# A change to a kernel

A Trainium2 kernel in raw Bass. Each change is traced through the code before it is run; then its result is given, and at the end why.

## The inputs

From the reference program:

~~~python
D_MODEL = 1024
BATCH = 1
SEQ = 256
DEPTH = 1
PLE_DIM = 256
HEAD_DIM = 64
D_MIX = D_MODEL
SB_HEADS = D_MIX // 2 // HEAD_DIM
RET_HEADS = D_MIX // 2 // HEAD_DIM
SB_WIDTH = SB_HEADS * HEAD_DIM
RET_WIDTH = RET_HEADS * HEAD_DIM
D_IN = 3 * SB_WIDTH + 4 * RET_WIDTH
Q_BLOCK = 128
RET_CHUNK = 128
ROPE_BASE = 10000.0
N_EXPERTS = 32
TOP_K = 4
D_EXPERT = D_MODEL
SWIGLU_LIMIT = 7.0
SWIGLU_ALPHA = 1.702
MOE_BLOCK = 128
EPS = 1e-6
GRID_W = 64
N_Q_HEADS = 8
N_KV_HEADS = 2
Q_PER_KV = N_Q_HEADS // N_KV_HEADS
ATTN_WIDTH = N_Q_HEADS * HEAD_DIM
KV_WIDTH = N_KV_HEADS * HEAD_DIM
ROPE_THETA = 10000.0
AXIAL_DIM = HEAD_DIM // 2
SSD_D_INNER = D_MODEL
SSD_HEADDIM = 64
SSD_HEADS = SSD_D_INNER // SSD_HEADDIM
SSD_GROUPS = 2
SSD_HEADS_PER_GROUP = SSD_HEADS // SSD_GROUPS
SSD_STATE = 128
CONV_K = 5
CHUNK = 128
CONV_CH = SSD_D_INNER + 2 * SSD_GROUPS * SSD_STATE
N_BRANCH = 2
D_FF = ((8 * D_MODEL // 3 + 255) // 256) * 256
D_IN_PROJ = sum(IN_SPLITS)
def setup_inputs(seed=0):
    out = dict(first_inputs(seed))
    for name, value in second_inputs(seed + 1).items():
        if name != "x":
            out[name + "_2"] = value
    return out
def setup_inputs(seed=0):
    import zlib
    import numpy as np
    out = dict(_drawn_inputs(seed))
    spreads = {}
    factors = {'sb_q_gain': 2.984,
     'b_up_gate': 4.549,
     'b_down': 5.169,
     'g_ple_norm': 8.0,
     'q_norm_2': 8.0,
     'k_norm_2': 8.0,
     'conv_b_2': 2.752}
    for name, (base, spread) in spreads.items():
        noise = np.random.default_rng([zlib.crc32(name.encode()), seed]).standard_normal(out[name].shape)
        drawn = base * np.exp(spread * noise) if base else spread * noise
        out[name] = __import__('jax').numpy.asarray(drawn.astype(out[name].dtype))
    for name, factor in factors.items():
        out[name] = (out[name] * factor).astype(out[name].dtype)
    return out
~~~

## The kernel

This version passes the check below. Parts that the changes do not touch are left out, as marked.

~~~python
from contextlib import ExitStack
import numpy as np
import concourse.bass as bass
from concourse import mybir
F32 = mybir.dt.float32
F32R = mybir.dt.float32r
I32 = mybir.dt.int32
U32 = mybir.dt.uint32
ALU = mybir.AluOpType
ACT = mybir.ActivationFunctionType
AX = mybir.AxisListType
P = 128
T = 256
NTB = T // P
D = 1024
KC = D // P
HD = 64
NH = 8
NSEG = 7
SEG_ORDER = (3, 4, 0, 1, 2, 5, 6)
E = 32
TOPK = 4
CAP = 64
PASSES = T // CAP
GROUP = 4
# ... lines 26 to 30 left out
SLOT = 2048
RING = 12
RAW = 8
BUF = 4
EXPERT_SLOT = (4, 6, 0, 2, 8, 10)
UPS = 4
PER_EXPERT = 6
# ... lines 38 to 40 left out
SSDH = 16
C_ID = 0
C_EPS = P
# ... lines 44 to 46 left out
C_NEG = C_EARLY + 5 * P
C_DM = C_NEG + P
# ... lines 49 to 54 left out
V_MIX, V_FFN, V_PLE, V_SSD, V_N1, V_N2 = (i * KC for i in range(6))
# ... lines 56 to 73 stand in the diff
PI2_C = float(2 * np.pi - PI2_A - np.float64(np.float32(2 * np.pi - PI2_A)))
# ... lines 75 to 89 left out
        at = C_DM + h * 2 * P
# ... lines 91 to 96 left out
    half = HD // 2
# ... lines 98 to 108 left out
def build_program(nc, a, out):
    w_in, w_out, w_up, w_down_e = a["w_in"][0], a["w_out"][0], a["w_up_gate"][0], a["w_down"][0]
    w_in2 = a["w_in_2"][0]
    pieces, number = [], {}
    def piece(name, src, chunks, width):
        number[name] = len(pieces)
# ... lines 115 to 120 left out
        for half in range(2):
            piece(("in", g, half), w_in[half * 512:(half + 1) * 512, g * 512:(g + 1) * 512], 4, 512)
    for half in range(2):
# ... lines 124 to 126 left out
    before_experts = len(pieces)
# ... lines 128 to 130 left out
    column_groups("ple_gate", a["w_ple_gate"][0], 0, 2)
# ... lines 132 to 150 left out
    keys = sorted(number, key=number.get)
    def raw_slot(key):
        n = number[key]
        return n % RAW if n < late else (n - late + FIRST_LATE) % RAW
    def landed_by(key):
        s = raw_slot(key)
        before = sum(1 for k in keys if raw_slot(k) == s and number[k] <= number[key])
# ... lines 158 to 160 left out
    with ExitStack() as ctx:
        def sb(name, cols, dt=F32, parts=P):
            return ctx.enter_context(nc.sbuf_tensor(name, [parts, cols], dt))
        sems = {}
        def sem(name):
# ... lines 166 to 172 stand in the diff
                 "ov_onehot ov_gathered ov_x ov_glu ov_sig ov_h ov_hT_ps ov_hT ov_y pass_end "
                 "x2 pT_ps pT ple_gate x3 dtT dt_ps dt_abs dt_sp a_exp adt cum_ps cum_done kv_sb q_sb conv silu_c "
# ... lines 175 to 182 left out
        bc = sb("bc", NBC)
        arena = sb("arena", 22 * 1024)
        vecT = sb("vecT", NVEC)
        stat = sb("stat", 128)
# ... lines 187 to 190 left out
        PS = ctx.enter_context(nc.psum_tensor("PS", [P, 8, 512], F32))
# ... lines 192 to 195 left out
        def cc(at, n=P, parts=P):
            return cst[0:parts, at:at + n]
        pos_i = nc.alloc_sbuf_tensor_at("pos_i", [P, T], I32, offset=arena_byte + 4 * 13312)
        flag_i = nc.alloc_sbuf_tensor_at("flag_i", [1, 100], I32, offset=arena_byte + 4 * 13184)
        ident = cc(C_ID)
        def area(at, n, parts=P):
            return arena[0:parts, at:at + n]
        def t3(ap, b):
            return ap.rearrange("p (b n) -> p b n", b=b)
        def banks(b, n):
            return PS[:, b:b + n, :].rearrange("p b n -> p (b n)")
# ... lines 207 to 210 left out
        X = area(0, 2048)
        XN = area(2048, 2048)
        XNT = pair("XNT", 4096, 6144, 2048)
        PR = [area(8192 + 1024 * g, 1024) for g in range(NSEG)]
        QKT = [area(15360, 1024), area(16384, 1024), PR[3], PR[4]]
        YT = pair("YT", 17408, 8192, 2048)
        SBT = [area(19456 + 768 * j, 768) for j in range(4)]
# ... lines 218 to 221 left out
        TMP = area(2048, 1024)
# ... lines 223 to 225 left out
        XNH, XNL = pair("XNS", 8192, 10240, 2048)
# ... lines 227 to 232 stand in the diff
        SPT = area(18432, 256)
        OH4 = parts_at("OH4", arena_byte + 4 * 18688, 2 * GROUP * CAP)
        OH = area(12288, 256)
        OHG = area(19712, 256)
        SEL = parts_at("SEL", arena_byte + 4 * 19968, P)
# ... lines 238 to 243 left out
        PIN = area(20992, 512)
        PT = pair("PT", 21504, 22016, 512)
        SG = area(8192, 2048)
# ... lines 247 to 278 left out
        HIGH = [parts_at(f"w_high{i}", ring_byte + 4 * SLOT * (RAW + i), SLOT) for i in range(BUF)]
        LOW = [parts_at(f"w_low{i}", ring_byte + 4 * SLOT * i, SLOT) for i in range(RAW)]
        def slot(s):
            return ring[:, s * SLOT:(s + 1) * SLOT]
# ... lines 283 to 292 left out
            def link(ins):
                n[0] += 1
                ins.then_inc(sem(name), 1)
                eng.wait_ge(sem(name), n[0])
# ... lines 297 to 309 left out
        FILL = (0, 1, 2, 3)
# ... lines 311 to 322 stand in the diff
            def load(key):
                n = number[key]
                if n >= RAW:
                    sp.wait_ge(sem("w_used"), place[keys[n - RAW]] + 1)
                fetch(key)
            def fetch(key):
                src, chunks, width = pieces[number[key]]
                s = raw_slot(key)
                sp.dma_start(slot(s)[:, 0:chunks * width].rearrange("p (k n) -> p k n", k=chunks), src).then_inc(landed[s], 16)
            for tb in range(NTB):
                sp.dma_start(X[:, tb * D:(tb + 1) * D], a["x"][0, tb * P:(tb + 1) * P, :]).then_inc(sem(("x_in0", "x_in1")[tb]), 16)
# ... lines 334 to 350 stand in the diff
                if j < UPS:
                    src = w_up[e, j * 256:(j + 1) * 256, :].rearrange("(p k) n -> p (k n)", p=P)
                else:
                    src = w_down_e[e, (j - UPS) * 512:(j - UPS + 1) * 512, :].rearrange("(p k) n -> p (k n)", p=P)
                sp.dma_start(slots2(EXPERT_SLOT[j]), src).then_inc(landed[EXPERT_SLOT[j]], 16)
            def expert_loads(e, turn):
                for j in range(PER_EXPERT):
                    sp.wait_ge(sem("w_used"), turn * PER_EXPERT + (before_experts - PER_EXPERT + j + 1))
# ... lines 359 to 361 left out
                    sp.wait_ge(sem("w_used"), max(n for n in range(late) if n % RAW in (s, s + 1)) + 1)
                else:
                    sp.wait_ge(sem("w_used"), before_experts)
# ... lines 365 to 367 left out
            sp.wait_ge(sem("flags"), 1)
            any_more = sp.value_load(flag_i[0:1, 96:97])
# ... lines 370 to 375 left out
                            sp.wait_ge(sem("w_used"), (p * E + e) * PER_EXPERT + (before_experts + PER_EXPERT * (E + 1)))
                            sp.sem_inc(sem("pass_end"), 1)
                        with sp.Else():
                            sp.wait_ge(sem("w_used"), (p * E + e) * PER_EXPERT + (before_experts + PER_EXPERT * E))
# ... lines 380 to 384 left out
                    sp.wait_ge(sem("w_used"), before_experts + PER_EXPERT * (ROUNDS - 1) + j // 2 + 1)
# ... lines 386 to 388 left out
                    sp.wait_ge(sem("w_used"), before_experts + PER_EXPERT * (E - 1) + j + 1)
# ... lines 390 to 396 left out
            for tb in range(NTB):
                sp.wait_ge(sem("done"), tb + 1)
                sp.dma_start(out[0, tb * P:(tb + 1) * P, :], X[:, tb * D:(tb + 1) * D]).then_inc(sem("out_stored"), 16)
            sp.wait_ge(sem("out_stored"), 2 * 16)
        @block.tensor
# ... lines 402 to 407 stand in the diff
                return nc.tensor.matmul(out, lhs[1], rhs[0], start=False, stop=stop)
            def transposes(src, bank, sem_name, ready, base):
                for tb in range(NTB):
                    pe.wait_ge(sem(ready), base + tb + 1)
                    for c in range(KC):
                        ins = nc.tensor.transpose(PS[:, bank + c // 2, (c % 2) * 256 + tb * P:(c % 2) * 256 + (tb + 1) * P],
                                                  t3(src, 2)[:, tb, c * P:(c + 1) * P], ident)
                        if tb == 1 and c % 2:
                            ins.then_inc(sem(sem_name), 1)
            def half_transposes(src, bank, sem_name):
                for c in range(4):
                    for tb in range(NTB):
                        ins = nc.tensor.transpose(PS[:, bank + c // 2, (c % 2) * 256 + tb * P:(c % 2) * 256 + (tb + 1) * P],
                                                  t3(src, 2)[:, tb, c * P:(c + 1) * P], ident)
                ins.then_inc(sem(sem_name), 1)
# ... lines 423 to 428 stand in the diff
            def takes(name, base):
# ... lines 430 to 451 left out
                ins.then_inc(sem("w_used"), 1)
# ... lines 453 to 461 left out
                ins.then_inc(sem("w_used"), 1)
# ... lines 463 to 469 left out
                ins.then_inc(sem("w_used"), 1)
# ... lines 471 to 482 left out
                ins.then_inc(sem("w_used"), 1)
            pe.wait_ge(sem("consts"), 16)
            pe.wait_ge(sem("xn"), 1)
# ... lines 486 to 500 left out
            def sb_z(b):
                if b == 0:
                    pe.wait_ge(sem("qkT"), 4)
# ... lines 504 to 512 left out
                ins.then_inc(sem("sb_z"), 1)
            def sb_tail(b):
                pe.wait_ge(sem("sb_m"), b + 1)
                if b:
                    pe.wait_ge(sem("yt"), b)
# ... lines 518 to 522 left out
                ins.then_inc(sem("sb_tail"), 1)
            def sb_pv(b):
                pe.wait_ge(sem("sb_e"), b + 1)
# ... lines 526 to 530 left out
                ins.then_inc(sem("sb_pv"), 1)
            seg(3, 0)
# ... lines 533 to 541 stand in the diff
            half_transposes(PR[3], 4, "qkT_ps")
            half_transposes(SWP, 6, "qkT_ps")
            seg(0, 0), seg(0, 1)
            pe.wait_ge(sem("qk_scaled"), 2)
            pe.wait_ge(sem("qkT"), 1)
# ... lines 547 to 550 left out
            pe.wait_ge(sem("qkT"), 2)
            half_transposes(PR[0], 4, "qkT_ps")
            seg(2, 0)
# ... lines 554 to 560 stand in the diff
            for b, (g, half) in enumerate(((5, 1), (6, 0), (6, 1))):
                sb_tail(b)
# ... lines 563 to 585 left out
                    pe.wait_ge(sem("yt"), 4)
# ... lines 587 to 591 left out
            ins.then_inc(sem("ret_y"), 1)
# ... lines 593 to 608 left out
            narrow_rows("router", 3)
# ... lines 610 to 625 stand in the diff
                    ins = nc.tensor.matmul(PS[64 * half:64 * half + E, 7, tb * P:(tb + 1) * P], t3(gate_of[:, :], 2)[:, tb, 0:E], ident,
                                           start=True, stop=True)
            ins.then_inc(sem("gT_ps"), 1)
# ... lines 629 to 647 left out
            def up_bias():
                for k in range(2):
                    nc.tensor.matmul(PS[:, 4 + k, :], SEL, BUP[:, k * 512:(k + 1) * 512], start=True, stop=False,
                                     skip_group_check=True)
# ... lines 652 to 661 left out
                    ins.then_inc(sem("w_used"), 1)
# ... lines 663 to 676 left out
                    ins.then_inc(sem("w_used"), 1)
            def scatter(sig):
                for tb in range(NTB):
                    for n in range(2):
                        ins = nc.tensor.matmul(PS[:, 2 * tb + n, :], SPT[64 * n:64 * n + 64, tb * P:(tb + 1) * P],
                                               YS[64 * n:64 * n + 64, :], start=False, stop=False, skip_group_check=True)
                ins.then_inc(sem(sig), 1)
# ... lines 684 to 689 left out
            pe.wait_ge(sem("late_in"), LATE_IN)
            pe.wait_ge(sem("bias_low"), 2)
            with pe.Fori(0, NGROUP // 2) as i:
                for u in range(2 * GROUP):
# ... lines 694 to 703 left out
                    pe.wait_ge(sem("y_slots"), e + 1)
# ... lines 705 to 710 stand in the diff
                    pe.wait_ge(sem("sT_slots"), e + 1)
                    pe.wait_ge(sem("hT"), e + 1)
                    down(e)
# ... lines 714 to 724 stand in the diff
                        with pe.If(more > 0):
# ... lines 726 to 736 left out
# ... lines 737 to 743 stand in the diff
                            pe.sem_inc(sem("ov_gathered"), 2)
                            pe.sem_inc(sem("ov_hT_ps"), 1)
                            pe.sem_inc(sem("scattered"), 1)
# ... lines 747 to 755 stand in the diff
# ... lines 756 to 774 left out
            ins.then_inc(sem("w_used"), 1)
# ... lines 776 to 942 left out
                ins.then_inc(sem("w_used"), 1)
        @block.scalar
        def _(act):
            link, _n = chain(act, "act_step")
            eps = cc(C_EPS, 1)
            act.dma_start(cst[:, 0:C_EARLY], a["consts"][:, 0:C_EARLY]).then_inc(sem("consts"), 16)
            vec_rows = [(V_MIX, KC, a["g_mix_norm"][0].rearrange("(r n) -> r n", n=P)),
# ... lines 950 to 955 left out
# ... lines 956 to 961 stand in the diff
                    m = done_splits[0]
                    if m >= BUF:
                        act.wait_ge(sem("w_used"), place[keys[m - BUF]] + 1)
                    split(m)
                    done_splits[0] += 1
            def split(m):
                key = keys[m]
                act.wait_ge(landed[raw_slot(key)], landed_by(key))
# ... lines 970 to 988 stand in the diff
                                                   ACT.Copy, scale=vecT[:, gain + c:gain + c + 1])
                    ins.then_inc(sem("xnT_high"), 1)
            def head_sd(i, n):
                act.wait_ge(sem("head_sq"), i)
                nc.scalar.activation(stat[:, 32:32 + n], stat[:, 8:8 + n], ACT.Sqrt, scale=1.0 / HD, bias=eps).then_inc(sem("head_sd"), 1)
            def group_out(at):
                g = SEG_ORDER[at]
                split_to(2 * at + (4 if at < 5 else 3))
                act.wait_ge(sem("w_used"), place[("in", g, 1)] + 1)
                dst, func = (TMP, ACT.Square) if at < 4 else (PR[g], ACT.Silu if g == NSEG - 1 else ACT.Copy)
# ... lines 999 to 1007 stand in the diff
            nc.scalar.activation(COS, ANG, ACT.Sin, scale=0.5).then_inc(sem("trig"), 1)
# ... lines 1009 to 1012 left out
# ... lines 1013 to 1020 stand in the diff
            sb_softplus(0)
            for b in range(4):
                if b < 3:
                    split_to(11 + b)
                act.wait_ge(sem("sb_t"), b + 1)
                nc.scalar.activation(SBT[2 + b % 2], SBT[2 + b % 2], ACT.Exp).then_inc(sem("sb_e"), 1)
# ... lines 1027 to 1029 left out
                    group_out(5)
# ... lines 1031 to 1079 stand in the diff
                        more = act.value_load(flag_i[0:1, bass.ds(p * E + e, 1)])
# ... lines 1081 to 1096 left out
                act.wait_ge(sem("w_used"), before_experts + PER_EXPERT * ROUNDS)
                for m in range(late, late + BUF):
                    split(m)
            with act.Else():
                for m in range(late, late + BUF):
                    act.wait_ge(sem("w_used"), before_experts + PER_EXPERT * (E - 1) + EXPERT_SLOT.index((RAW + m % BUF) // 2 * 2) + 1)
# ... lines 1103 to 1116 stand in the diff
            act.dma_start(ROTT, a["consts"][:, C_ROT:C_ROT + 2 * T]).then_inc(sem("late_in"), 16)
# ... lines 1118 to 1124 left out
            act.wait_ge(sem("w_used"), place["dt"] + 1)
# ... lines 1126 to 1138 left out
            act.wait_ge(sem("w_used"), place[("q", 0, 1)] + 1)
            nc.scalar.activation(t3(SQ2[:, 0:1024], 2), PS[:, 0:2, :], ACT.Square).then_inc(sem("q_sb"), 1)
            split_to(number["kv"] + 3)
            act.wait_ge(sem("w_used"), place["kv"] + 1)
# ... lines 1143 to 1149 left out
                act.wait_ge(sem("w_used"), place[("gates", u, 1)] + 1)
# ... lines 1151 to 1180 left out
                    act.wait_ge(sem("w_used"), place[("z", g, 1)] + 1)
# ... lines 1182 to 1194 left out
            def post_norm(key, first_rows):
                split_to(number[key] + 2)
                load_table(ACT.Sqrt)
                for tb in range(NTB):
# ... lines 1199 to 1201 left out
                        act.wait_ge(sem("w_used"), place[key] + 1)
                    link(nc.scalar.activation(XN[:, tb * D:(tb + 1) * D], banks(4 + 2 * tb, 2), ACT.Square,
                                              accum_out=stat[:, tb:tb + 1]))
                    nc.scalar.activation(stat[:, 2 + tb:3 + tb], stat[:, tb:tb + 1], ACT.Sqrt, scale=1.0 / D,
                                         bias=eps).then_inc(sem("post_sd"), 1)
# ... lines 1207 to 1212 left out
                act.wait_ge(sem("w_used"), place[("gate", j)] + 1)
# ... lines 1214 to 1219 left out
        def _(dve):
# ... lines 1221 to 1223 left out
            def norm(i, src=X, dst=XN):
                for tb in range(NTB):
                    dve.wait_ge(sem("rms"), 2 * i + tb + 1)
                    link(V.reciprocal(stat[:, 6 + tb:7 + tb], stat[:, 2 + tb:3 + tb]))
# ... lines 1228 to 1235 stand in the diff
                        ins = stt(XNT[1][:, cols], PS[:, NORM_BANK[i] + b, (c % 2) * 256:(c % 2) * 256 + 256],
                                  vecT[:, gain + c:gain + c + 1], XNT[0][:, cols].bitcast(F32), ALU.mult, ALU.subtract)
                    ins.then_inc(sem("xnT"), 1)
# ... lines 1239 to 1260 left out
            norm(0)
            dve.wait_ge(sem("vecT_ps"), 1)
# ... lines 1263 to 1269 stand in the diff
            link(ts(TURN, ANG, TWO_PI_INV, ROUND, ALU.mult, ALU.add))
# ... lines 1271 to 1273 left out
            ts(ANG, ANG, PI_IN, -PI_IN, ALU.min, ALU.max).then_inc(sem("trig_r"), 1)
            dve.wait_ge(sem("trig"), 2)
# ... lines 1276 to 1296 left out
                dve.wait_ge(sem("qkT_ps"), 2 * n + 2)
# ... lines 1298 to 1300 left out
                tt(out, out, ROT, ALU.add).then_inc(sem("qkT"), 1)
# ... lines 1302 to 1312 left out
            dve.wait_ge(sem("qkT_ps"), 5)
            ts(QKT[0], banks(4, 2), gains1[:, 4:5], None, ALU.mult).then_inc(sem("qkT"), 1)
            dve.wait_ge(sem("qkT_ps"), 6)
            ts(QKT[1], banks(6, 2), gains1[:, 5:6], None, ALU.mult).then_inc(sem("qkT"), 1)
            z, tail = PS[:, 4:6, 0:384], PS[:, 6:8, 0:384]
            t0, t1 = (t3(x, 2) for x in SBT[:2])
# ... lines 1319 to 1321 left out
                low(YT[1][:, cols], PS[:, 6, 0:256], YT[0][:, cols]).then_inc(sem("yt"), 1)
            for b in range(4):
                t3_ = t3(SBT[2 + b % 2], 2)
                dve.wait_ge(sem("sb_l"), b + 1)
                stt(t1, z, 0.0, t0, ALU.max, ALU.add).then_inc(sem("sb_m"), 1)
                stt(t3_, z, 0.0, t0, ALU.min, ALU.subtract).then_inc(sem("sb_z_read"), 1)
                if b:
                    yt_low(b - 1)
# ... lines 1330 to 1335 stand in the diff
                dve.wait_ge(sem("ret_s"), h + 1)
                dm = cc(C_DM + h * 256, 256)
# ... lines 1338 to 1343 left out
            dve.wait_ge(sem("ret_y"), 1)
# ... lines 1345 to 1357 left out
            for b in range(2):
# ... lines 1359 to 1364 stand in the diff
                tt(x, x, banks(2 * tb, 2), ALU.add).then_inc(sem("x1"), 1)
# ... lines 1366 to 1372 stand in the diff
                V.reciprocal(stat[:, 6 + tb:7 + tb], stat[:, 2 + tb:3 + tb]).then_inc(sem("xn"), 1)
# ... lines 1374 to 1381 left out
            dve.wait_ge(sem("xn"), 4)
# ... lines 1383 to 1434 left out
            def gathered_out(sig):
                tt(XG[0][:, 0:512].rearrange("p (c s) -> p c s", c=KC), PS[:, 6, :].rearrange("p (c s) -> p c s", c=KC),
                   spread_last(gain_pairs, CAP), ALU.mult).then_inc(sem(sig), 1)
            slots0 = cc(C_SLOT)
            group_one_hots(0)
            select(0).then_inc(sem("sel"), 1)
# ... lines 1441 to 1450 stand in the diff
            V.tensor_copy(flag_i[0:1, 0:97], flag_f[0:1, 0:97]).then_inc(sem("flags"), 1)
            dve.wait_ge(sem("flags"), 1)
# ... lines 1453 to 1458 stand in the diff
                    q, e = u % GROUP, i * (2 * GROUP) + u
# ... lines 1460 to 1463 left out
                    dve.wait_ge(sem("w_used"), e * PER_EXPERT + (before_experts + UPS))
# ... lines 1465 to 1472 left out
                    dve.wait_ge(sem("w_used"), e * PER_EXPERT + (before_experts + PER_EXPERT))
                    V.tensor_copy(YS, PS[:, 7, :]).then_inc(sem("y_slots"), 1)
# ... lines 1475 to 1481 stand in the diff
                    with dve.Fori(0, E) as e:
# ... lines 1483 to 1489 stand in the diff
                            one_hot_weighted(e, 0, slots)
# ... lines 1491 to 1494 left out
                            dve.wait_ge(sem("w_used"), t * PER_EXPERT + (before_experts + UPS + PER_EXPERT * E))
# ... lines 1496 to 1502 left out
                            dve.wait_ge(sem("w_used"), t * PER_EXPERT + (before_experts + PER_EXPERT * (E + 1)))
                            V.tensor_copy(YS, PS[:, 7, :]).then_inc(sem("ov_y"), 1)
                            dve.wait_ge(sem("ov_y"), t + 1)
                            dve.sem_inc(sem("pass_end"), 1)
                        with dve.Else():
                            for s in ("ov_onehot", "ov_x", "ov_glu", "ov_h", "ov_y"):
                                dve.sem_inc(sem(s), 1)
# ... lines 1510 to 1529 stand in the diff
                tt(x, x, sg, ALU.add).then_inc(sem("x3"), 1)
# ... lines 1531 to 1534 left out
                dve.wait_ge(sem("w_used"), place[("xbc", pair)] + 1)
# ... lines 1536 to 1590 left out
            dve.wait_ge(sem("late_in"), LATE_IN + 16)
# ... lines 1592 to 1684 left out
            for g in range(2):
                dve.wait_ge(sem("w_used"), place[("attn_proj", g)] + 1)
                part = g4[:, :, g * 512:(g + 1) * 512]
# ... lines 1688 to 1713 left out
                dve.wait_ge(sem("w_used"), place[("up", j)] + 1)
# ... lines 1715 to 1722 left out
        def _(pool):
# ... lines 1724 to 1730 stand in the diff
                ins.then_inc(sem("w_low"), 1)
_INS = ["x", "p", "positions", "g_mix_norm", "w_in", "sb_q_gain", "sb_k_gain", "ret_q_gain", "ret_k_gain",
# ... lines 1733 to 1752 left out
~~~

## The check

Each version is built for the chip and then run in the instruction-level simulator with its race detector on. The run must end, and the outputs must be finite and agree with the reference within bounds. A version can fail by a data race, a semaphore race, a deadlock, NaN or inf, wrong values, a read of memory that it has not written, or a refusal by the build. The simulator fills memory that was never written with NaN and refuses most reads of bytes that still belong to an earlier tile. The race detector takes semaphore waits and drains, with what follows from them, as order. Queue order serves between TensorE's matmuls and transposes, except in the row-tile case below; on another engine it does not order a compute instruction's write after an earlier compute instruction's read, whatever the distance. It also counts as data races, when nothing orders them, two engines on one PSUM bank and 32-partition quadrant, reads included; two matmuls from different row tiles of one tiling mode into one bank and quadrant; and two Pool instructions in which different Q7 cores both read or both write the same 16 partitions, the cores being counted from each operand's start partition. A wait on an engine's compute instruction covers its earlier compute instructions. Most reads of SBUF or PSUM bytes last written under another tensor's name are refused, padding included.

## Change 1, to the kernel above

~~~diff
--- before.py
+++ after.py
@@ -56,18 +56,14 @@
 V_CW = 6 * KC
 V_CB = V_CW + CONVK * CC
 NVEC = V_CB + CC
-B_SBQ, B_SBK, B_RQ, B_RK, B_Q2, B_K2 = (i * HD for i in range(6))
-B_GG = 6 * HD
+B_SBQ, B_SBK, B_RQ, B_RK, B_Q2, B_K2 = 0, HD, 2 * HD, 4 * HD, 6 * HD, 8 * HD
+B_GG = 10 * HD
 B_GB = B_GG + 512
 B_RT = B_GB + 512
 B_DTB = B_RT + E
 B_ALOG = B_DTB + 2 * SSDH
 B_DSK = B_ALOG + 2 * SSDH
-B_Q2S = B_DSK + SSDH
-B_K2S = B_Q2S + HD
-B_RQS = B_K2S + HD
-B_RKS = B_RQS + HD
-NBC = B_RKS + HD
+NBC = B_DSK + SSDH
 TWO_PI_INV = float(1.0 / (2 * np.pi))
 PI2_A = 6.28125
 PI2_B = float(np.float32(2 * np.pi - PI2_A))
@@ -166,7 +162,7 @@
             return sems[name]
         names = ("consts consts_late vecs gains x_in0 x_in1 late_in post2_in w_used dve_step act_step vecT_ps vecT "
                  "rms xn xnT_ps xnT_high xnT w_high w_low yt_high ybT_high pT_high attT_high attn_out first_rows sb_z_read proj_sb head_sq head_sd "
-                 "qkT_ps qkT sb_z sb_a sb_l sb_m sb_tail sb_t sb_e sb_pv yt trig_r trig "
+                 "qkT_ps qkT sb_z first_low sb_l sb_m sb_tail sb_t sb_e sb_pv yt trig_r trig "
                  "qk_scaled ret_s ret_w ret_y yb ybT_ps ybT x1 "
                  "logitT logit_ps neg_max ex mask pos_ps flags gates gT_ps gT "
                  "xn_high xn_low bias_high bias_low onehot weighted sel gathered spread x_slots glu sig h_done hT_ps hT sT_slots y_slots scattered "
@@ -227,6 +223,7 @@
         XG = [area(4096 + 2048 * j, 2048) for j in range(2)]
         BUR = area(12288, 1024)
         BUP = parts_at("BUP", arena_byte + 4 * 13312, 1024)
+        BDS = area(15360, 512)
         GLU, SIG, LIN, HH = (area(15360 + 512 * j, 512) for j in range(4))
         HTS = area(17408, 512)
         YS = area(17920, 512)
@@ -311,12 +308,14 @@
         NORM_BANK = (4, 4, 4, 4, 0, 0)
         FIRST_ROUNDS = (6, 4, 5, 7)
         LATE_IN = 7 * 16
-        GAINS = [(B_SBQ, "sb_q_gain"), (B_SBK, "sb_k_gain"), (B_RQ, "ret_q_gain"), (B_RK, "ret_k_gain"),
-                 (B_Q2, "q_norm_2"), (B_K2, "k_norm_2"), (B_GG, "ret_gn_gain"), (B_GB, "ret_gn_bias"),
-                 (B_RT, "b_router"), (B_DTB, "dt_bias_f_2"), (B_DTB + SSDH, "dt_bias_b_2"),
+        FIRST_LOW = 2
+        GAINS = [(B_GG, "ret_gn_gain"), (B_GB, "ret_gn_bias"), (B_RT, "b_router"), (B_DTB, "dt_bias_f_2"), (B_DTB + SSDH, "dt_bias_b_2"),
                  (B_ALOG, "a_log_f_2"), (B_ALOG + SSDH, "a_log_b_2"), (B_DSK, "d_skip_2")]
-        SWAPPED = [(B_Q2S, "q_norm_2", 2), (B_K2S, "k_norm_2", 2), (B_RQS, "ret_q_gain", 1), (B_RKS, "ret_k_gain", 1)]
-        GAINS_IN = (1 + len(GAINS) + 2 * len(SWAPPED)) * 16
+        HEAD_ROWS = [(B_RQ, "ret_q_gain"), (B_RQ + HD, "ret_q_gain"), (B_RK, "ret_k_gain"), (B_RK + HD, "ret_k_gain"),
+                     (B_SBQ, "sb_q_gain"), (B_SBK, "sb_k_gain"), (B_Q2, "q_norm_2"), (B_K2, "k_norm_2")]
+        SWAPPED = [(B_Q2 + HD, "q_norm_2"), (B_K2 + HD, "k_norm_2")]
+        GAINS_IN = (1 + len(HEAD_ROWS) + 2 * len(SWAPPED)) * 16
+        LATE_CONSTS = (1 + len(GAINS)) * 16
         block = ctx.enter_context(nc.Block())
         @block.sync
         def _(sp):
@@ -334,17 +333,12 @@
             for key in keys[:3]:
                 load(key)
             sp.dma_start(pos_i[:, :], a["positions"].to_broadcast([P, T])).then_inc(sem("gains"), 16)
-            for at, name in GAINS:
-                n = a[name].shape[1]
-                sp.dma_start(bc[:, at:at + n], a[name].to_broadcast([P, n])).then_inc(sem("gains"), 16)
-            for at, name, parts in SWAPPED:
-                dst = bc[:, at:at + HD].rearrange("p (i b j) -> p i b j", i=parts, b=2)
-                src = a[name].to_broadcast([P, HD]).rearrange("p (i b j) -> p i b j", i=parts, b=2)
-                for b in range(2):
-                    sp.dma_start(dst[:, :, b, :], src[:, :, 1 - b, :]).then_inc(sem("gains"), 16)
             for key in keys[3:RAW]:
                 load(key)
             sp.dma_start(cst[:, C_EARLY:], a["consts"][:, C_EARLY:NCST]).then_inc(sem("consts_late"), 16)
+            for at, name in GAINS:
+                n = a[name].shape[1]
+                sp.dma_start(bc[:, at:at + n], a[name].to_broadcast([P, n])).then_inc(sem("consts_late"), 16)
             for key in keys[RAW:late]:
                 load(key)
             def expert_load(e, j):
@@ -402,6 +396,8 @@
         def _(pe):
             def arrived(key):
                 pe.wait_ge(sem("w_low"), number[key] + 1)
+                if number[key] < FIRST_LOW:
+                    pe.wait_ge(sem("first_low"), number[key] + 1)
             def product(out, lhs, rhs, start, stop):
                 nc.tensor.matmul(out, lhs[0], rhs[0], start=start, stop=False)
                 nc.tensor.matmul(out, lhs[0], rhs[1], start=False, stop=False)
@@ -423,6 +419,8 @@
             def norm_T(i):
                 if i == 1:
                     transposes(X, NORM_BANK[i], "xnT_ps", "x1", 0)
+                elif i == 2:
+                    transposes(X, NORM_BANK[i], "xnT_ps", "x2", 0)
                 else:
                     transposes(NY if i == 4 else XN, NORM_BANK[i], "xnT_ps", "xn", 2 * i)
             T_ready = [None, 0]
@@ -533,9 +531,9 @@
             seg(3, 1)
             seg(4, 0), seg(4, 1)
             pe.wait_ge(sem("gains"), GAINS_IN)
-            for j, at in enumerate((B_RQ, B_RQS, B_RK, B_RKS, B_SBQ, B_SBK, B_Q2, B_Q2S, B_K2, B_K2S)):
+            for j, at in enumerate((B_RQ, B_RQ + HD // 2, B_RK, B_RK + HD // 2, B_SBQ, B_SBK, B_Q2, B_Q2 + HD, B_K2, B_K2 + HD)):
                 for odd in range(2):
-                    ins = nc.tensor.matmul(PS[64 * odd:64 * odd + 64, 4, j:j + 1], bc[:, at:at + HD], cc(C_ID, 1), start=True, stop=True)
+                    ins = nc.tensor.matmul(PS[64 * odd:64 * odd + 64, 4, j:j + 1], bc[0:1, at:at + HD], cc(C_ID, 1, 1), start=True, stop=True)
             ins.then_inc(sem("vecT_ps"), 1)
             pe.wait_ge(sem("qk_scaled"), 1)
             pe.wait_ge(sem("vecT"), 2)
@@ -554,7 +552,7 @@
             pe.wait_ge(sem("qk_scaled"), 4)
             half_transposes(PR[1], 6, "qkT_ps")
             seg(2, 1)
-            pe.wait_ge(sem("consts_late"), 16)
+            pe.wait_ge(sem("consts_late"), LATE_CONSTS)
             sb_z(0)
             seg(5, 0)
             pe.wait_ge(sem("proj_sb"), 5)
@@ -610,16 +608,17 @@
             pe.wait_ge(sem("logitT"), 1)
             narrow_transposes(LGT, 3, "logit_ps")
             pe.wait_ge(sem("y_slots"), 1)
+            pe.wait_ge(sem("bias_low"), 2)
             for b in range(3):
-                nc.tensor.matmul(PS[:, b, :], SEL.bitcast(F32), cc(C_DM, 512), start=True, stop=False, skip_group_check=True)
+                nc.tensor.matmul(PS[:, b, :], SEL, BUP[:, 0:512], start=True, stop=False, skip_group_check=True)
             pe.wait_ge(sem("mask"), 1)
-            nc.tensor.matmul(PS[:, 3, :], SEL.bitcast(F32), cc(C_DM, 512), start=True, stop=False, skip_group_check=True)
             m = t3(MASK, 2)
             nc.tensor.matmul(PS[:, 5, 0:E], cc(C_LT), m[:, 0, :], start=True, stop=True)
             nc.tensor.matmul(PS[:, 5, E:2 * E], cc(C_ONE), m[:, 0, :], start=True, stop=False)
             nc.tensor.matmul(PS[:, 5, E:2 * E], cc(C_LT), m[:, 1, :], start=False, stop=True)
             nc.tensor.matmul(PS[:, 5, 2 * E:3 * E], cc(C_ONE), m[:, 0, :], start=True, stop=False)
             nc.tensor.matmul(PS[:, 5, 2 * E:3 * E], cc(C_ONE), m[:, 1, :], start=False, stop=True).then_inc(sem("pos_ps"), 1)
+            nc.tensor.matmul(PS[:, 3, :], SEL, BUP[:, 0:512], start=True, stop=False, skip_group_check=True)
             pe.wait_ge(sem("gates"), 1)
             for half in range(2):
                 for tb in range(NTB):
@@ -705,6 +704,9 @@
                     scatter("scattered")
                     pe.wait_ge(sem("weighted"), e + 1)
                     spread("spread")
+                    if u == GROUP:
+                        pe.wait_ge(sem("flags"), 1)
+                        any_more = pe.value_load(flag_i[0:1, 96:97])
                     pe.wait_ge(sem("h_done"), e + 1)
                     pe.wait_ge(sem("x_slots"), e + 4)
                     h_transposes("hT_ps")
@@ -714,11 +716,15 @@
                     if q == 0:
                         pe.wait_ge(sem("onehot"), i * 2 + (u // GROUP + 2))
                     gather_round(q)
-            pe.wait_ge(sem("y_slots"), E + 1)
-            scatter("scattered")
-            pe.wait_ge(sem("flags"), 1)
-            any_more = pe.value_load(flag_i[0:1, 96:97])
+            def last_scatter():
+                pe.wait_ge(sem("y_slots"), E + 1)
+                for tb in range(NTB):
+                    for n in range(2):
+                        ins = nc.tensor.matmul(PS[:, 2 * tb + n, :], SPT[64 * n:64 * n + 64, tb * P:(tb + 1) * P],
+                                               YS[64 * n:64 * n + 64, :], start=False, stop=False, skip_group_check=True)
+                    ins.then_inc(sem("scattered"), 1)
             with pe.If(any_more > 0):
+                last_scatter()
                 with pe.Fori(0, PASSES - 1) as p:
                     with pe.Fori(0, E) as e:
                         more = pe.value_load(flag_i[0:1, bass.ds(p * E + e, 1)])
@@ -737,7 +743,7 @@
                             down(t + E)
                             pe.wait_ge(sem("ov_y"), t + 1)
                             scatter("scattered")
-                            pe.wait_ge(sem("scattered"), t + (E + 2))
+                            pe.wait_ge(sem("scattered"), t + (E + 3))
                             pe.sem_inc(sem("pass_end"), 1)
                         with pe.Else():
                             pe.sem_inc(sem("w_used"), PER_EXPERT)
@@ -747,9 +753,9 @@
                         pe.nop()
                 pe.nop()
             with pe.Else():
-                pe.wait_ge(sem("scattered"), E + 1)
+                last_scatter()
+                pe.wait_ge(sem("w_used"), before_experts + PER_EXPERT * E)
                 pe.sem_inc(sem("w_used"), PER_EXPERT * (PASSES - 1) * E)
-                pe.sem_inc(sem("scattered"), (PASSES - 1) * E)
             pe.nop()
             norm_T(2)
             takes("xnT", 8)
@@ -956,6 +962,12 @@
                         (V_CB, CC, a["conv_b_2"][0].rearrange("(r n) -> r n", n=P))]
             for at, rows, src in vec_rows:
                 act.dma_start(VECS[at:at + rows, :], src).then_inc(sem("vecs"), 16)
+            for at, name in HEAD_ROWS:
+                act.dma_start(bc[0:1, at:at + HD], a[name]).then_inc(sem("gains"), 16)
+            for at, name in SWAPPED:
+                dst, src = (x.rearrange("o (i b j) -> o i b j", i=2, b=2) for x in (bc[0:1, at:at + HD], a[name]))
+                for b in range(2):
+                    act.dma_start(dst[:, :, b, :], src[:, :, 1 - b, :]).then_inc(sem("gains"), 16)
             done_splits = [0]
             def split_to(n):
                 while done_splits[0] <= min(n, len(keys) - 1):
@@ -970,19 +982,21 @@
                 nc.scalar.activation(HIGH[m % BUF][:, 0:size(key)], slot(raw_slot(key))[:, 0:size(key)], ACT.Copy).then_inc(sem("w_high"), 1)
             def load_table(func):
                 link(nc.scalar.activation(stat[:, 122:123], eps, func))
+            def square(tb, ready, src=X, scratch=XN):
+                if ready:
+                    act.wait_ge(sem(ready), tb + 1)
+                else:
+                    act.wait_ge(sem(("x_in0", "x_in1")[tb]), 16)
+                link(nc.scalar.activation(scratch[:, tb * D:(tb + 1) * D], src[:, tb * D:(tb + 1) * D], ACT.Square,
+                                          accum_out=stat[:, tb:tb + 1]))
+                nc.scalar.activation(stat[:, 2 + tb:3 + tb], stat[:, tb:tb + 1], ACT.Sqrt, scale=1.0 / D,
+                                     bias=eps).then_inc(sem("rms"), 1)
             def norm(i, ready, src=X, scratch=XN):
                 load_table(ACT.Sqrt)
                 for tb in range(NTB):
-                    if ready:
-                        act.wait_ge(sem(ready), tb + 1)
-                    else:
-                        act.wait_ge(sem(("x_in0", "x_in1")[tb]), 16)
-                    link(nc.scalar.activation(scratch[:, tb * D:(tb + 1) * D], src[:, tb * D:(tb + 1) * D], ACT.Square,
-                                              accum_out=stat[:, tb:tb + 1]))
-                    nc.scalar.activation(stat[:, 2 + tb:3 + tb], stat[:, tb:tb + 1], ACT.Sqrt, scale=1.0 / D,
-                                         bias=eps).then_inc(sem("rms"), 1)
-            def norm_evac(i, gain):
-                for b in range(4):
+                    square(tb, ready, src, scratch)
+            def norm_evac(i, gain, banks_of=range(4)):
+                for b in banks_of:
                     act.wait_ge(sem("xnT_ps"), 4 * i + b + 1)
                     for c in (2 * b, 2 * b + 1):
                         ins = nc.scalar.activation(XNT[0][:, c * 256:(c + 1) * 256], PS[:, NORM_BANK[i] + b, (c % 2) * 256:(c % 2) * 256 + 256],
@@ -999,9 +1013,11 @@
                 nc.scalar.activation(dst, banks(2 * (at % 2), 2), func).then_inc(sem("proj_sb"), 1)
             act.wait_ge(sem("consts"), 16)
             norm(0, None)
-            split_to(2)
+            split_to(0)
             act.wait_ge(sem("vecT"), 1)
-            norm_evac(0, V_MIX)
+            norm_evac(0, V_MIX, (0, 1))
+            split_to(1)
+            norm_evac(0, V_MIX, (2, 3))
             split_to(3)
             act.wait_ge(sem("trig_r"), 1)
             nc.scalar.activation(SIN, ANG, ACT.Sin).then_inc(sem("trig"), 1)
@@ -1013,8 +1029,7 @@
             t0 = t3(SBT[0], 2)
             def sb_softplus(b):
                 act.wait_ge(sem("sb_z"), b + 1)
-                nc.scalar.activation(t0, z, ACT.Abs).then_inc(sem("sb_a"), 1)
-                act.wait_ge(sem("sb_a"), b + 1)
+                link(nc.scalar.activation(t0, z, ACT.Abs))
                 link(nc.scalar.activation(t0, t0, ACT.Exp, scale=-1.0))
                 nc.scalar.activation(t0, t0, ACT.Ln, bias=1.0).then_inc(sem("sb_l"), 1)
             group_out(4)
@@ -1031,49 +1046,51 @@
                 act.wait_ge(sem("sb_pv"), b + 1)
                 nc.scalar.activation(YT[0][:, b * 256:(b + 1) * 256], PS[:, 6, 0:256], ACT.Copy).then_inc(sem("yt_high"), 1)
             group_out(6)
+            act.wait_ge(sem("ret_y"), 1)
+            up_rows = a["b_up_gate"][0].rearrange("e (k h n) -> h e k n", k=2, h=2)
+            for h in range(2):
+                for part in range(2):
+                    at = 64 * h + 32 * part
+                    act.dma_start(BUR[at:at + E, :].rearrange("e (k n) -> e k n", k=2), up_rows[h]).then_inc(sem("late_in"), 16)
+            for half in range(2):
+                act.dma_start(BDS[64 * half:64 * half + E, :], a["b_down"][0][:, half * 512:(half + 1) * 512]).then_inc(sem("late_in"), 16)
+            act.dma_start(t3(PIN, 2), a["p"][0][0].rearrange("(b p) d -> p b d", p=P)).then_inc(sem("late_in"), 16)
             head_sd(5, 16)
             split_to(before_experts - 1)
             for b in range(2):
                 act.wait_ge(sem("ybT_ps"), b + 1)
                 nc.scalar.activation(YT[0][:, 1024 + b * 512:1536 + b * 512], PS[:, 6 + b, :], ACT.Copy).then_inc(sem("ybT_high"), 1)
-            norm(1, "x1")
+            act.wait_ge(sem("late_in"), LATE_IN)
+            nc.scalar.activation(BUP, BUR, ACT.Copy).then_inc(sem("bias_high"), 1)
+            load_table(ACT.Sqrt)
+            square(0, "x1")
             norm_evac(1, V_FFN)
-            up_rows = a["b_up_gate"][0].rearrange("e (k h n) -> h e k n", k=2, h=2)
-            for h in range(2):
-                for part in range(2):
-                    at = 64 * h + 32 * part
-                    act.dma_start(BUR[at:at + E, :].rearrange("e (k n) -> e k n", k=2), up_rows[h]).then_inc(sem("late_in"), 16)
+            square(1, "x1")
             for tb in range(NTB):
                 act.wait_ge(sem("xn"), 2 + tb + 1)
                 nc.scalar.activation(feature_pairs(XNH, tb), pairs_of(X, tb), ACT.Copy, scale=stat[:, 6 + tb:7 + tb]).then_inc(sem("xn_high"), 1)
                 if tb == 0:
                     act.wait_ge(sem("w_used"), place["router"] + 1)
                     nc.scalar.activation(LGT, PS[0:E, 3, 0:256], ACT.Copy).then_inc(sem("logitT"), 1)
-            act.wait_ge(sem("y_slots"), 1)
-            for half in range(2):
-                act.dma_start(YS[64 * half:64 * half + E, :], a["b_down"][0][:, half * 512:(half + 1) * 512]).then_inc(sem("late_in"), 16)
-            act.dma_start(t3(PIN, 2), a["p"][0][0].rearrange("(b p) d -> p b d", p=P)).then_inc(sem("late_in"), 16)
             load_table(ACT.Exp)
             act.wait_ge(sem("neg_max"), 1)
             for tb in range(NTB):
                 nc.scalar.activation(EXM[:, tb * E:(tb + 1) * E], logit[:, tb * E:(tb + 1) * E], ACT.Exp,
                                      bias=stat[:, 4 + tb:5 + tb]).then_inc(sem("ex"), 1)
-            act.wait_ge(sem("late_in"), LATE_IN)
-            nc.scalar.activation(BUP, BUR, ACT.Copy).then_inc(sem("bias_high"), 1)
             act.wait_ge(sem("gT_ps"), 1)
             link(nc.scalar.activation(SPT[0:E, :], PS[0:E, 7, 0:256], ACT.Copy))
             nc.scalar.activation(SPT[64:64 + E, :], PS[64:64 + E, 7, 0:256], ACT.Copy).then_inc(sem("gT"), 1)
             def sigmoid(sig_in, sig_out, value):
                 act.wait_ge(sem(sig_in), value)
                 nc.scalar.activation(SIG, GLU, ACT.Sigmoid, scale=1.702).then_inc(sem(sig_out), 1)
+            act.wait_ge(sem("flags"), 1)
+            any_more = act.value_load(flag_i[0:1, 96:97])
             with act.Fori(0, E) as e:
                 sigmoid("glu", "sig", e + 1)
                 act.wait_ge(sem("spread"), e + 1)
                 nc.scalar.activation(SPT, PS[:, 7, 0:256], ACT.Copy).then_inc(sem("sT_slots"), 1)
                 act.wait_ge(sem("hT_ps"), e + 1)
                 nc.scalar.activation(HTS, PS[:, 6, :], ACT.Copy).then_inc(sem("hT"), 1)
-            act.wait_ge(sem("flags"), 1)
-            any_more = act.value_load(flag_i[0:1, 96:97])
             with act.If(any_more > 0):
                 with act.Fori(0, PASSES - 1) as p:
                     with act.Fori(0, E) as e:
@@ -1103,14 +1120,18 @@
                     split(m)
             done_splits[0] = late + BUF
             act.nop()
+            load_table(ACT.Sqrt)
+            norm_evac(2, V_PLE)
             norm(2, "x2")
-            norm_evac(2, V_PLE)
             split_to(number[("ple_proj")])
             act.wait_ge(sem("pT_ps"), 1)
             nc.scalar.activation(PT[0], PS[:, 6, :], ACT.Copy).then_inc(sem("pT_high"), 1)
             split_to(number[("ple_gate", 1, 1)] + 3)
             act.wait_ge(sem("w_used"), place[("ple_gate", 1, 1)] + 1)
-            nc.scalar.activation(SG, banks(0, 4), ACT.Sigmoid).then_inc(sem("ple_gate"), 1)
+            for tb in range(NTB):
+                act.wait_ge(sem("xn"), 2 * 2 + tb + 1)
+                nc.scalar.activation(SG[:, tb * D:(tb + 1) * D], banks(2 * tb, 2), ACT.Sigmoid,
+                                     scale=stat[:, 6 + tb:7 + tb]).then_inc(sem("ple_gate"), 1)
             split_to(number["ple_proj"] + 3)
             norm(3, "x3")
             norm_evac(3, V_N1)
@@ -1228,8 +1249,8 @@
                     ts(dst[:, tb * D:(tb + 1) * D], src[:, tb * D:(tb + 1) * D], stat[:, 6 + tb:7 + tb], None, ALU.mult).then_inc(sem("xn"), 1)
             def low(out, value, high):
                 return tt(out, value, high.bitcast(F32), ALU.subtract)
-            def norm_evac(i, gain):
-                for b in range(4):
+            def norm_evac(i, gain, banks_of=range(4)):
+                for b in banks_of:
                     dve.wait_ge(sem("xnT_high"), 4 * i + b + 1)
                     for c in (2 * b, 2 * b + 1):
                         cols = slice(c * 256, (c + 1) * 256)
@@ -1263,7 +1284,14 @@
             link(V.tensor_copy(gain_pairs, PS[:, 0, NVEC:NVEC + KC]))
             V.tensor_copy(vecT[:, :], PS[:, 0, 0:NVEC]).then_inc(sem("vecT"), 1)
             dve.wait_ge(sem("vecT"), 1)
-            norm_evac(0, V_MIX)
+            def first_low(m):
+                dve.wait_ge(sem("w_high"), m + 1)
+                at = slice(SLOT // 2, SLOT)
+                low(LOW[raw_slot(keys[m])][:, at], slot(raw_slot(keys[m]))[:, at], HIGH[m % BUF][:, at]).then_inc(sem("first_low"), 1)
+            first_low(0)
+            norm_evac(0, V_MIX, (0, 1))
+            first_low(1)
+            norm_evac(0, V_MIX, (2, 3))
             dve.wait_ge(sem("gains"), GAINS_IN)
             link(V.tensor_copy(ANG, pos_i[:, :]))
             link(ts(ANG, ANG, cc(C_FRQ, 1), None, ALU.mult))
@@ -1330,6 +1358,7 @@
                 dve.wait_ge(sem("sb_z_read"), b + 1)
                 dve.wait_ge(sem("sb_tail"), b + 1)
                 tt(t3_, t3_, tail, ALU.subtract).then_inc(sem("sb_t"), 1)
+            link(V.memset(BDS, 0.0))
             for h in range(NH):
                 if h == 2:
                     yt_low(3)
@@ -1359,6 +1388,9 @@
                 dve.wait_ge(sem("ybT_high"), b + 1)
                 cols = slice(1024 + b * 512, 1536 + b * 512)
                 low(YT[1][:, cols], PS[:, 6 + b, :], YT[0][:, cols]).then_inc(sem("ybT"), 1)
+            dve.wait_ge(sem("bias_high"), 1)
+            for at in (32, 96):
+                low(BUP[at:at + E, :], BUR[at:at + E, :], BUP[at:at + E, :]).then_inc(sem("bias_low"), 1)
             for tb, (name, n) in enumerate((("first_rows", 1), ("w_used", place[("out", 1, 1)] + 1))):
                 dve.wait_ge(sem(name), n)
                 x = X[:, tb * D:(tb + 1) * D]
@@ -1366,7 +1398,7 @@
             dve.wait_ge(sem("x1"), 2)
             link(V.memset(SPT, 0.0))
             link(V.memset(SEL.bitcast(F32), 0.0))
-            V.memset(YS, 0.0).then_inc(sem("y_slots"), 1)
+            V.tensor_copy(YS, BDS).then_inc(sem("y_slots"), 1)
             norm_evac(1, V_FFN)
             for tb in range(NTB):
                 dve.wait_ge(sem("rms"), 2 + tb + 1)
@@ -1441,10 +1473,6 @@
             for q in range(4):
                 dve.wait_ge(sem("gathered"), q + 1)
                 group_round_out(XG[0], q, FIRST_ROUNDS[q])
-                if q == 0:
-                    dve.wait_ge(sem("bias_high"), 1)
-                    for at in (32, 96):
-                        low(BUP[at:at + E, :], BUR[at:at + E, :], BUP[at:at + E, :]).then_inc(sem("bias_low"), 1)
             for p in range(PASSES - 1):
                 link(ts(flag_f[0:1, p * E:(p + 1) * E], counts, float(CAP * (p + 1)), None, ALU.is_gt))
             link(V.reduce_max(flag_f[0:1, 96:97], flag_f[0:1, 0:E], AX.X))
@@ -1453,6 +1481,8 @@
             dve.wait_ge(sem("gates"), 1)
             for tb in range(NTB):
                 link(ts(XN[:, tb * D:(tb + 1) * D], X[:, tb * D:(tb + 1) * D], stat[:, 6 + tb:7 + tb], None, ALU.mult))
+            dve.wait_ge(sem("flags"), 1)
+            any_more = dve.value_load(flag_i[0:1, 96:97])
             start = count[0]
             with dve.Fori(0, NGROUP // 2) as i:
                 for u in range(2 * GROUP):
@@ -1475,7 +1505,6 @@
                     dve.wait_ge(sem("gathered"), e + (GROUP + 1))
                     group_round_out(XG[(u // GROUP + 1) % 2], q)
             count[0] = start + 2 * E
-            any_more = dve.value_load(flag_i[0:1, 96:97])
             start = count[0]
             with dve.If(any_more > 0):
                 with dve.Fori(0, PASSES - 1) as p:
@@ -1483,7 +1512,7 @@
                         more = dve.value_load(flag_i[0:1, bass.ds(p * E + e, 1)])
                         with dve.If(more > 0):
                             t = p * E + e
-                            dve.wait_ge(sem("scattered"), t + (E + 1))
+                            dve.wait_ge(sem("scattered"), t + (E + 2))
                             slots = cst[:, bass.ds(p * P + (C_SLOT + P), P)]
                             one_hot(e, 0, slots)
                             one_hot(e, 1, slots)
@@ -1510,20 +1539,23 @@
                             dve.sem_inc(sem("dve_step"), 2)
                         dve.nop()
                 dve.nop()
+                dve.wait_ge(sem("scattered"), E + 2 + (PASSES - 1) * E)
             with dve.Else():
                 dve.sem_inc(sem("dve_step"), 2 * (PASSES - 1) * E)
             count[0] = start + 2 * (PASSES - 1) * E
-            dve.wait_ge(sem("scattered"), E + 1 + (PASSES - 1) * E)
             for tb in range(NTB):
+                dve.wait_ge(sem("scattered"), E + tb + 1)
                 x = X[:, tb * D:(tb + 1) * D]
                 tt(x, x, banks(2 * tb, 2), ALU.add).then_inc(sem("x2"), 1)
             dve.wait_ge(sem("x2"), 2)
-            norm(2)
             norm_evac(2, V_PLE)
+            for tb in range(NTB):
+                dve.wait_ge(sem("rms"), 2 * 2 + tb + 1)
+                V.reciprocal(stat[:, 6 + tb:7 + tb], stat[:, 2 + tb:3 + tb]).then_inc(sem("xn"), 1)
             dve.wait_ge(sem("pT_high"), 1)
             low(PT[1], PS[:, 6, :], PT[0]).then_inc(sem("pT"), 1)
-            dve.wait_ge(sem("ple_gate"), 1)
             for tb, (name, n) in enumerate((("first_rows", 2), ("w_used", place["ple_proj"] + 1))):
+                dve.wait_ge(sem("ple_gate"), tb + 1)
                 dve.wait_ge(sem(name), n)
                 x, sg = X[:, tb * D:(tb + 1) * D], SG[:, tb * D:(tb + 1) * D]
                 link(tt(sg, sg, banks(4 + 2 * tb, 2), ALU.mult))
@@ -1724,7 +1756,7 @@
             for m, key in enumerate(keys):
                 pool.wait_ge(sem("w_high"), m + 1)
                 quarter = size(key) // 4
-                for part in range(4):
+                for part in range(2 if m < FIRST_LOW else 4):
                     at = slice(part * quarter, (part + 1) * quarter)
                     ins = nc.gpsimd.tensor_tensor(LOW[raw_slot(key)][:, at], slot(raw_slot(key))[:, at], HIGH[m % BUF][:, at].bitcast(F32),
                                                   ALU.subtract)
~~~

### Trace

1. Hunks in order.
 - bc offsets: head gains packed, swapped rows reduced to two, NBC smaller.
 - `sb_a` leaves the names, `first_low` enters.
 - BDS = area(15360, 512).
 - FIRST_LOW, GAINS, HEAD_ROWS, SWAPPED, GAINS_IN, LATE_CONSTS; the GAINS loads move to `consts_late`.
 - `arrived` waits `first_low`; `norm_T(2)` transposes X; gain matmuls use K = 1.
 - Zeroing matmuls of banks 0-3 use SEL and BUP; the one for bank 3 moves behind `pos_ps`.
 - `any_more` loads move; `last_scatter` increments `scattered` twice.
 - ACT: head rows by DMA, `square`, partial `norm_evac`, bias DMAs after `ret_y`, PLE scale in the sigmoid.
 - DVE: `first_low`, BDS memset, early `bias_low`, YS copied from BDS, x2 per block, deferred norm 2.
 - Pool: two quarters for pieces 0 and 1.

2. Gain rows. B_RQ = 128 holds the 64 gains twice, so the window at 128+32 gives halves 2,1: the old swap with one part. B_RK = 256 likewise. Q2 is 384, swapped 448; K2 is 512, swapped 576; B_GG = 640. Nothing overlaps. The sum over K = 1 is `bc[0:1, ...]` times ident[0,0] = 1, as the old column of ident selected row 0. Both outputs come from row tile 0, at columns 0 and 64. `gains` gets 1 + 8 + 2*2 = 13 increments of 16, equal to GAINS_IN. An unprinted reader of these bc rows on all partitions cannot be excluded.

3. `consts_late`: one cst DMA and eight GAINS make 9*16 = LATE_CONSTS, and PE waits for the whole before `sb_z(0)`. B_GG, B_RT and the later rows are consumed far behind that.

4. `first_low`. For m = 0, size 2048: Pool does parts 0 and 1 (0:1024), DVE 1024:2048. Both wait `w_high` m+1, and `arrived` waits for both results. Can HIGH[0] be overwritten at m = 4 while DVE reads it? ACT waits `w_used` of keys[0], whose matmul waited `first_low`. ACT gives split 0 before it waits `vecT`; split 1 comes between banks 1 and 2, and DVE's order matches. No cycle forms.

5. BDS memset over QKT[0] (15360..16384). Its PE readers are `sb_z`; DVE has passed `sb_l` for b = 3, which follows `sb_z` 4. The memset is linked, then comes `ret_w` to PE, `ret_y`, and ACT's DMA, so memset and DMA are ordered. BUR covers PR[4], BUP covers PR[5]; the PE reads of both come before `ret_y`. PIN (20992..21504) covers part of SBT[2], whose exp is read by `sb_pv`, also earlier. Whether group-norm scratch in the omitted DVE lines uses any of these areas is not printed. LATE_IN: 4 + 2 + 1 = 7 DMAs. DVE's copy from BDS follows `bias_high`, which ACT gives after waiting `late_in`.

6. BUP in the zeroing matmuls: the four BUR loads cover rows 0..127, ACT copies all 1024 columns, DVE rewrites rows 32..63 and 96..127, and PE waits `bias_low` 2. So BUP is written and finite. SEL is zeroed under a link before `y_slots` 1, which PE waits. SEL is read as float32r although the memset wrote it as F32; the Trainium skill does not say whether a builder objects.

7. Who writes SEL next, and is the last zeroing read over by then? Before, the bank 3 matmul stood in front of the position matmuls, and the last of those carries `.then_inc(sem("pos_ps"), 1)`. A wait on it covered the SEL read. Now `nc.tensor.matmul(PS[:, 3, :], SEL, BUP[:, 0:512], ...)` stands behind that increment. DVE's path after `mask` is: `gates`, positions from `pos_ps`, `group_one_hots(0)`, then `select(0).then_inc(sem("sel"), 1)`, which rewrites SEL.

8. What later PE signal could order the two? The next PE increment is `gT_ps`, after the wait on `gates`. Its printed consumer is ACT, which writes SPT and gives `gT`. DVE's printed wait on `gathered` q+1 comes after `select(0)`. So in the printed lines nothing between `pos_ps` and `select(0)` covers the moved read. The matmul is behind the signal in the queue, and a wait covers earlier instructions only. The body of `select` and lines 1383-1434 are left out; a wait on `gT_ps`, `gT` or similar there would close it. Positions, gates and one-hots need none of those.

9. Bank 3 itself: the matmul is still behind `mask` and before the scatters, so the logit reads there are no newly exposed access.

10. `any_more`. `flags` is given by DVE before its main loop, after four rounds of `gathered`. PE issues those rounds before its loop, and ACT has supplied `gT` before it waits. At u = GROUP PE loads on every trip, the same value. No deadlock.

11. `scattered`: E in the loop gives 32; `last_scatter` gives 33 for tb 0 and 34 for tb 1. DVE waits 33, then 34. Overflow t = 0 waits E+2 = 34, and PE after its scatter waits 35; the end is E+2+(PASSES-1)*E = 130. In PE's Else, `w_used` is awaited at PER_EXPERT*E before the sequencer increment, which orders the two.

12. Deferred norm 2. `norm_T(2)` waits `x2` tb+1 and writes banks 4-7 while DVE reads only 0-3. ACT evacuates, then squares; DVE evacuates, waits `rms` 5 and 6, and gives `xn` 5 and 6; the sigmoid waits those and scales per token on banks(2*tb, 2). The scale commutes with the gate product, so values agree. `ple_gate` has two increments and two waits. Norm 1, split around the evacuation, keeps `rms` 3 and 4 before DVE's reciprocals.

13. Weighing: counts, packing, and norm algebra hold. The one printed order that is lost is PE's SEL read for bank 3 against DVE's `select(0)`. A happens-before detector would report that however far apart in time they run, unless an omitted DVE wait covers it. Next come the early DMAs over areas whose scratch users are unprinted, also data races, and the float32r view of SEL at the build. The forecast is a data race on SEL, with moderate confidence.

Verdict before the run: it fails with a data race (chance of passing: 42 in 100).

### Result

The version failed with a data race.

~~~text
RaceCondition: Single-core race (core 0)
WRITE(SEL_59) without proper synchronization with prior op READ(SEL_59) which is PE instruction #692, but this WRITE is only synchronized with PE instructions through #691.
Prior Instruction I-1247 :  PE Matmult out=[dt.float32@PS_set+1536:[[4096, 128], [1, 512]]] in=[dt.float32r@BUP_57_set:[[1024, 128], [1, 512]], dt.float32r@SEL_59_set:[[128, 128], [1, 128]]] start_tensor_calc=True stop_tensor_calc=False tile_size=(128, 128) tile_position=(0, 0) 
Current Instruction I-6095 : DVE TensorCopy out=[dt.float32r@SEL_59_set:[[128, 64], [1, 64]]] in=[dt.float32@cst_set+3492:[[3526, 64], [0, 64]]] 
~~~

## Trying a fix

Steps 7 and 8 found this. PE #692 is the bank 3 zeroing read of SEL; #691 is the last position matmul, with `pos_ps`. DVE's SEL write is ordered only through #691. The read must precede that increment, which needs no new wait.

~~~diff
--- before.py
+++ after.py
@@ -613,4 +613,5 @@
                 nc.tensor.matmul(PS[:, b, :], SEL, BUP[:, 0:512], start=True, stop=False, skip_group_check=True)
             pe.wait_ge(sem("mask"), 1)
+            nc.tensor.matmul(PS[:, 3, :], SEL, BUP[:, 0:512], start=True, stop=False, skip_group_check=True)
             m = t3(MASK, 2)
             nc.tensor.matmul(PS[:, 5, 0:E], cc(C_LT), m[:, 0, :], start=True, stop=True)
@@ -619,5 +620,4 @@
             nc.tensor.matmul(PS[:, 5, 2 * E:3 * E], cc(C_ONE), m[:, 0, :], start=True, stop=False)
             nc.tensor.matmul(PS[:, 5, 2 * E:3 * E], cc(C_ONE), m[:, 1, :], start=False, stop=True).then_inc(sem("pos_ps"), 1)
-            nc.tensor.matmul(PS[:, 3, :], SEL, BUP[:, 0:512], start=True, stop=False, skip_group_check=True)
             pe.wait_ge(sem("gates"), 1)
             for half in range(2):
~~~

The four SEL reads now stand before the matmul that gives `pos_ps`, so DVE's wait covers them. Bank 3 is still zeroed after `mask`, as in the passing kernel, and the SEL and BUP operands stay. No count or address changes. The run had reached `select`, beyond the early bias loads, without an earlier report. What remains is a later fault hidden so far, in the last scatter or the deferred norm 2, whose printed counts agree. Chance of passing: 80 in 100.

The patched version passed the check.

The run confirms that the read of `SEL` for bank 3 lacked an order before DVE's write, and that putting it before the `pos_ps` increment supplies one. It shows no second fault; the patched version was not run on a chip. The patch cures the fault with no added wait. It gives up the one part of the change that put this matmul behind the position matmuls. Directly in front of the last position matmul would serve as well.

## Why change 1 failed

The deciding rule comes from the check: a wait on an engine's compute instruction covers its earlier compute instructions, not later ones. Before the change the bank 3 zeroing stood in front of the position matmuls, so DVE's wait on `pos_ps` also covered its read of `SEL`. That wait stands in lines left out; the message bears it out, since it orders the write after PE #691 and no further.

On a chip the hazard is real. The Trainium skill's architecture overview says engines run independently and unsynchronised access to the same memory is a hazard. An early write would put bias values into bank 3 instead of zeros. How often timing would expose it is not run.

The trace in hindsight. Steps 7 and 8 decided it, and they hold.

Recounted: 13 increments of 16 for `gains`, 9 for `consts_late`, 7 for `late_in`, `scattered` values 34, 35 and 130, and `xn` 5 and 6 all hold. Step 11 leaves `before_experts` out of the `w_used` value that PE's Else awaits, which changes no conclusion. Step 1 calls `NBC` smaller, which is false: `B_GG` rises by 256 and the four swapped rows of 64 at the end go, so `NBC` stays 1776. This changes no conclusion either.

Step 8 left open whether the omitted body of `select`, or omitted lines before it, held a covering wait; the failing run shows none there. Step 5 left scratch users of the early DMA areas open, step 6 the float32r view of `SEL`, and step 2 other readers of the `bc` rows. The patched version keeps all three and passes, so the check finds no fault in them.

To carry over. When a compute instruction that reads a buffer is moved past the increment on its own engine, find the next writer of that buffer and check that some wait, its own or one it follows through other engines, orders it behind a signal given by the moved read or by a later compute instruction or drain of that engine.
